# A change to a kernel

A Trainium2 kernel in raw Bass. Each change is traced through the code before it is run; then its result is given, and at the end why.

## The inputs

From the reference program:

~~~python
D_MODEL = 1024
BATCH = 1
SEQ = 256
DEPTH = 2
D_FF = 2816
N_NORMS = 6
EPS = 1e-6
HEAD_DIM = 64
CONV_CH = 512
CONV_K = 31
SWA_HQ = 8
SWA_HKV = 2
SWA_G = SWA_HQ // SWA_HKV
WINDOW = 128
BLK = 128
FOX_H = 16
AB_IN = 2 * CONV_CH + SWA_HQ * HEAD_DIM + 2 * SWA_HKV * HEAD_DIM
AB_OUT = CONV_CH + SWA_HQ * HEAD_DIM
FOX_IN = 3 * FOX_H * HEAD_DIM + FOX_H
FOX_OUT = FOX_H * HEAD_DIM
NEG = -1e30
CHUNK = 64
N_A_LAYERS = DEPTH // 2
N_B_LAYERS = DEPTH - N_A_LAYERS
A_HEADS = 8
A_DQK = D_MODEL // 16
A_DV = D_MODEL // 8
A_QK = A_HEADS * A_DQK
A_V = A_HEADS * A_DV
A_IN = 2 * A_QK + 2 * A_V + 2 * A_HEADS
B_HEADS = 16
B_DH = D_MODEL // B_HEADS
B_DIM = B_HEADS * B_DH
LEFT_CHUNKS = 8
BAND = (LEFT_CHUNKS + 1) * CHUNK
MAX_REL = 256
N_REL = 2 * MAX_REL + 1
D_FF_2 = -(-8 * D_MODEL // (3 * 256)) * 256
NEG_INIT = -1e30
_drawn_inputs = setup_inputs
def setup_inputs(seed=0):
    out = dict(first_inputs(seed))
    for name, value in second_inputs(seed + 1).items():
        if name != "x":
            out[name + "_2"] = value
    return out
def setup_inputs(seed=0):
    import zlib
    import numpy as np
    out = dict(_drawn_inputs(seed))
    spreads = {}
    factors = {'a_g_head_2': 4.106, 'b_rel_bias_2': 8.0, 'kv_norm_g_2': 5.711}
    for name, (base, spread) in spreads.items():
        noise = np.random.default_rng([zlib.crc32(name.encode()), seed]).standard_normal(out[name].shape)
        drawn = base * np.exp(spread * noise) if base else spread * noise
        out[name] = __import__('jax').numpy.asarray(drawn.astype(out[name].dtype))
    for name, factor in factors.items():
        out[name] = (out[name] * factor).astype(out[name].dtype)
    return out
~~~

## The kernel

This version passes the check below. Parts that the changes do not touch are left out, as marked.

~~~python
from contextlib import ExitStack
import concourse.bass as bass
from concourse import mybir
F32 = mybir.dt.float32
F32R = mybir.dt.float32r
BF16 = mybir.dt.bfloat16
ALU = mybir.AluOpType
ACT = mybir.ActivationFunctionType
AX_X = mybir.AxisListType.X
P = 128
S = 256
T = S // P
D = 1024
KB = D // P
FF = 2816
FC = 256
NC = FF // FC
PIECE = 2048
RING = 3
CH = 512
CB = CH // P
TAPS = 31
# ... lines 23 to 26 left out
TABLES = "natural_log_exp_and_others"
SILU_TABLES = "silu_and_others"
SIGMOID_TABLES = "sigmoid_and_others"
SWA, FOX, MLSTM, REL = range(4)
HEADS = {SWA: 8, FOX: 16, MLSTM: 8, REL: 16}
HEAD0 = {SWA: 0, FOX: 8, MLSTM: 24, REL: 32}
HEAD0_AUG = {FOX: 0, MLSTM: 16}
O_PAIR0 = {SWA: 0, FOX: 4, REL: 12}
O_BLOCK = {SWA: 4, FOX: 0, REL: 0}
GATES = {FOX: 0, MLSTM: 2}
# ... lines 37 to 43 stand in the diff
        nonlocal piece
        steps.append(dict(kind=kind, piece=piece, n=n_pieces, **more))
        piece += n_pieces
    def ffn(index, pre_g, post_g, block):
        add("pre", g=pre_g)
        add("ffn", 2 * NC + NC, index=index, block=block)
        add("post", g=post_g, scale=0.5)
# ... lines 51 to 115 left out
def program(nc, A, out):
# ... lines 117 to 121 left out
    with ExitStack() as ctx:
        def sb(name, shape, dt=F32):
            return ctx.enter_context(nc.sbuf_tensor(name, shape, dt))
        def sem(name):
            return ctx.enter_context(nc.semaphore(name))
        raw = [sb(f"raw{i}", [P, PIECE]) for i in range(RING)]
        w_hi = [sb(f"w_hi{i}", [P, PIECE], F32R) for i in range(RING)]
        w_lo = [sb(f"w_lo{i}", [P, PIECE], F32R) for i in range(RING)]
# ... lines 130 to 132 left out
        xt_hi = sb("xt_hi", [P, KB, S], F32R)
        xt_lo = sb("xt_lo", [P, KB, S], F32R)
# ... lines 135 to 137 left out
        rstd = sb("rstd", [P, T])
        pssq = sb("pssq", [P, T])
        plnv = sb("plnv", [P, T])
        prstd = sb("prstd", [P, T])
        epst = sb("epst", [P, 1])
        eps4t = sb("eps4t", [P, 1])
# ... lines 144 to 152 stand in the diff
        flip = sb("flip", [P, P])
        mean_w = sb("mean_w", [P, P])
        ident_b = sb("ident_b", [P, P], BF16)
        causal_b = sb("causal_b", [P, P], BF16)
        chunk_b = sb("chunk_b", [P, P], BF16)
# ... lines 158 to 192 left out
        prob = [shared[:, i * 3 * P:(i + 1) * 3 * P] for i in range(3)]
        prob_t = [shared[:, i * 3 * P:(i + 1) * 3 * P] for i in range(3, 5)]
# ... lines 195 to 198 left out
        em = sb("em", [P, 48, T])
        rmass = sb("rmass", [P, 48, T])
        hs_ms = sb("hs_ms", [P, T, 8])
        hs_r = sb("hs_r", [P, T, 8])
        ps = ctx.enter_context(nc.psum_tensor("ps", [P, 8, 512], F32))
# ... lines 204 to 210 stand in the diff
        hi_made = sem("hi_made")
        lo_made = sem("lo_made")
        piece_used = sem("piece_used")
        x_landed = [sem(f"x_landed{t}") for t in range(T)]
        small_landed = sem("small_landed")
# ... lines 216 to 219 left out
        consts_made = sem("consts_made")
        dve_step = sem("dve_step")
        act_step = sem("act_step")
        rstd_made = sem("rstd_made")
        xn_made = sem("xn_made")
        prstd_made = sem("prstd_made")
        normed_y = sem("normed_y")
        x_added = sem("x_added")
        turned = sem("turned")
# ... lines 229 to 236 stand in the diff
        ht_hi_made = sem("ht_hi_made")
        ht_lo_made = sem("ht_lo_made")
        gates_made = sem("gates_made")
        proj_read = sem("proj_read")
# ... lines 241 to 285 left out
        def proj_source(s):
# ... lines 287 to 289 left out
            part, at = what[0], int(what[1])
# ... lines 291 to 320 left out
        def _(sp):
            def piece(p, pairs, more=0):
                slot = p % RING
                if p >= RING or not isinstance(more, int):
                    split_sem, count = lo_count(p - RING)
                    sp.wait_ge(split_sem, count + more)
                for dst, src in pairs(raw[slot]):
                    sp.dma_start(dst, src).then_inc(raw_landed[slot], 16)
            def gate_up(wg, wu, c, half):
                def pairs(r):
                    v = r[:, :].rearrange("p (k n) -> p k n", k=4)
                    return [(v[:, :, 0:FC], rows(wg, half * 512, 4, c * FC, FC)),
                            (v[:, :, FC:2 * FC], rows(wu, half * 512, 4, c * FC, FC))]
                return pairs
            def down(wd, c):
                def pairs(r):
                    v = r[:, :].rearrange("p (k n) -> p k n", k=2)
                    return [(v[:, k, :], wd[bass.ds(c * FC + k * P, P), :]) for k in range(2)]
                return pairs
# ... lines 340 to 350 left out
            for s in steps:
                p = s["piece"]
                if s["kind"] == "ffn":
# ... lines 354 to 358 left out
                    def chunk(c, q, more=0):
# ... lines 360 to 385 left out
        def _(pool):
            def spread(v, n=P):
                return v.partition_broadcast(n)
            def gate_columns(m):
                pool.dma_start(zw[:, :, :], rows(IN_W[m], 0, KB, IN_COL[m, "z"], 16)).then_inc(zw_landed, 16)
# ... lines 391 to 393 left out
            def const(ins):
                nonlocal n_const
                n_const += 1
                ins.then_inc(consts_made, 1)
            def select(m, pattern, base, mult, fill, op=ALU.not_equal):
                pool.wait_ge(consts_made, n_const)
# ... lines 400 to 405 left out
            def gain_load(u):
                s = gained[u]
                if u >= 2:
                    last = gained[u - 2]
                    if last["kind"] == "post":
                        pool.wait_ge(normed_y, 4 * (last["at_normed"] + 1))
# ... lines 412 to 437 left out
            pool.wait_ge(consts_made, n_const)
            const(nc.gpsimd.memset(row_b[0:96, :], 1.0))
            pool.wait_ge(consts_made, n_const)
            for group in range(3):
                const(nc.gpsimd.memset(row_a[32 * group:32 * group + 16, :], 1.0))
                pool.wait_ge(consts_made, n_const)
                const(nc.gpsimd.memset(row_b[32 * group:32 * group + 16, :], 0.0))
                pool.wait_ge(consts_made, n_const)
            const(nc.gpsimd.iota(dist[:, :], pattern=[[-1, S]], base=P, channel_multiplier=1,
                                 allow_small_or_imprecise_dtypes=True))
            for h in range(8):
                pool.wait_ge(consts_made, n_const)
# ... lines 450 to 458 left out
            def lo(p):
                slot = p % RING
                pool.wait_ge(hi_made, p + 1)
                nc.gpsimd.tensor_tensor(w_lo[slot][:, :], raw[slot][:, :], w_hi[slot][:, :].bitcast(F32),
                                        ALU.subtract).then_inc(lo_pool, 1)
# ... lines 464 to 470 left out
            for u, s in enumerate(gained):
# ... lines 472 to 476 left out
                if u + 2 < len(gained):
                    ahead = gained[u + 2]
                    if ahead.get("loads") == MLSTM:
# ... lines 480 to 482 left out
                        pool.wait_ge(x_added, 4 * ahead["post"]["at"])
# ... lines 484 to 495 left out
        def _(act):
# ... lines 497 to 504 left out
            def hi(p, more=0, more_landed=0):
                slot = p % RING
                act.wait_ge(raw_landed[slot], landed(p) + more_landed)
                if p >= RING or not isinstance(more, int):
                    act.wait_ge(piece_used, p - RING + 1 + more)
                nc.scalar.copy(w_hi[slot][:, :], raw[slot][:, :]).then_inc(hi_made, 1)
            hi_upto, hi_skip = next_splits(hi)
            def root(src, ln, dst, eps_tile, made):
# ... lines 513 to 515 left out
                nc.scalar.activation(dst, ln, ACT.Exp, scale=-0.5).then_inc(made, 1)
            def post_square(s, t):
                if s["g"] is None:
                    return
                if t == 0:
                    act.wait_ge(y_tile0, s["y"] + 1)
                else:
                    act.wait_ge(piece_used, s["piece"])
# ... lines 524 to 531 left out
            def pre_square(s, t):
                if s["post"]:
                    act.wait_ge(x_added, 4 * s["post"]["at"] + 2 * t + 2)
# ... lines 535 to 540 left out
            def turn(s, *groups):
                for g in groups:
                    t, half, bank = group_place(s, g)
                    act.wait_ge(turned, 4 * s["turn"] + g + 1)
                    nc.scalar.copy(xt_hi[:, 4 * half:4 * half + 4, t * P:(t + 1) * P],
                                   ps[:, bank, :].rearrange("p (k n) -> p k n", k=4)).then_inc(xt_hi_made, 1)
            def norms(s):
                if s.get("loads") in (FOX, MLSTM):
                    act.wait_ge(zw_landed, 32 * (1 + (s["loads"] == MLSTM)))
                    nc.scalar.copy(zw_hi[:, :, :], zw[:, :, :]).then_inc(zw_split, 1)
# ... lines 551 to 571 left out
                elif steps[steps.index(s) + 1]["mixer"] == SWA:
# ... lines 573 to 579 left out
                    hi_upto(p + RING - 1)
                else:
                    post_square(post, 0)
                    hi_upto(p + 1)
                    pre_square(s, 0)
                    post_square(post, 1)
                    turn(s, 0, 1)
                    pre_square(s, 1)
                    turn(s, 2, 3)
# ... lines 589 to 624 stand in the diff
                last = s["piece"] + s["n"] - 1
                if what == "a0":
                    act.wait_ge(conv_turned, 1)
                    nc.scalar.copy(conv_cols[:, :, :],
                                   ps[:, 7, 0:CB * (TAPS + 3)].rearrange("p (b n) -> p b n", b=CB))\
                        .then_inc(conv_ready, 1)
                if what in ("a0", "o0"):
                    nc.scalar.preload_act_table_set(SIGMOID_TABLES)
                if s["n"] == 2:
                    hi_upto(last + RING - 1)
                if s["n"]:
                    act.wait_ge(piece_used, last + 1)
                if form == "feature":
                    blocks = ps[:, b0:b0 + 4, 0:S]
                    if what[0] == "a":
                        at = 2 * int(what[1])
# ... lines 641 to 643 left out
                    elif what[0] == "k":
                        at = 4 * int(what[1])
# ... lines 646 to 653 left out
                    else:
                        at = 8 * int(what[1])
# ... lines 656 to 658 left out
                elif form == "token":
                    at = 512 * int(what[1])
# ... lines 661 to 684 left out
            def mix(s):
                m = s["mixer"]
                H = HEADS[m]
                for i in range(H + 3):
                    n = HEAD0[m] + i
                    if i < H:
                        bank = i % (2 if m == MLSTM else 4)
# ... lines 692 to 694 left out
                        if m == SWA:
                            nc.scalar.activation(em[:, n, :], ntop[:, n, :], ACT.Exp, bias=sinks[:, i:i + 1])
                        for q in range(T):
                            cols = slice(P * q, P * q + P * (q + 1))
                            sums = {} if m == MLSTM else dict(accum_out=mass[:, n, q:q + 1])
                            done = nc.scalar.activation(prob[i % 3][:, cols], ps[:, bank, cols], ACT.Exp,
                                                        bias=ntop[:, n, q:q + 1], **sums)
                        done.then_inc(prob_made, 1)
                    if m == SWA and 0 <= i - 1 < H:
                        act.wait_ge(rmass_made, n)
                        for q in range(T):
                            cols = slice(P * q, P * q + P * (q + 1))
                            pr = prob[(i - 1) % 3][:, cols]
                            done = nc.scalar.activation(pr, pr, ACT.Copy, scale=rmass[:, n - 1, q:q + 1])
                        done.then_inc(prob_normed, 1)
# ... lines 710 to 716 stand in the diff
                    j = i - 3
                    if m == MLSTM and j >= 0:
                        head_squares(j, n - 3)
                    if m == MLSTM and i == H:
                        turn(s, 0, 1)
                    if m != MLSTM and j > 0 and j % 2:
                        act.wait_ge(o_made, n - 3 + 1)
                        nc.scalar.copy(xt_hi[:, O_BLOCK[m] + j // 2, :], ps[:, 6 + (j // 2) % 2, 0:S])\
                            .then_inc(o_hi_made, 1)
                if m == SWA:
                    hi_upto(s["piece"] + RING)
                    twos = [slice(2 * g, 2 * g + 2) for g in range(2)]
                    for g, two in enumerate(twos):
# ... lines 730 to 737 left out
                    for g, two in enumerate(twos):
                        act.wait_ge(conv_normed, g + 1)
                        for b in (2 * g, 2 * g + 1):
                            link(nc.scalar.activation(a_sq[:, b, :], a_in[:, b, :], ACT.Silu,
                                                      bias=conv_cols[:, b, TAPS + 2:TAPS + 3],
                                                      scale=conv_cols[:, b, TAPS + 1:TAPS + 2]))
                        linked()
                        nc.scalar.copy(xt_hi[:, two, :], a_sq[:, two, :]).then_inc(conv_hi, 1)
# ... lines 746 to 748 left out
            def head_squares(j, n):
# ... lines 750 to 760 left out
                if j % 4 == 3:
                    act.wait_ge(hs_sq, j + 1)
                    four = slice(j - 3, j + 1)
                    link(nc.scalar.activation(hs_ms[:, :, four], hs_ms[:, :, four], ACT.Ln, bias=epst[:, 0:1],
                                              scale=1.0 / P))
# ... lines 766 to 772 left out
            act.wait_ge(consts_made, 4)
# ... lines 774 to 790 left out
        def _(dve):
# ... lines 792 to 799 left out
            def lo(p, more=0):
                if p in pool_pieces:
                    return
                slot = p % RING
                dve.wait_ge(hi_made, p + 1 + more)
                nc.vector.tensor_tensor(w_lo[slot][:, :], raw[slot][:, :], w_hi[slot][:, :].bitcast(F32),
                                        ALU.subtract).then_inc(lo_made, 1)
# ... lines 807 to 811 left out
            def post_half(s, t, half):
                y, xh = ps[:, 2 * t + half, :], half_cols(x, t, half)
                if s["g"] is None:
                    if t == 0:
                        dve.wait_ge(y_tile0, s["y"] + 1)
                    else:
                        dve.wait_ge(piece_used, s["piece"])
# ... lines 819 to 822 left out
                nc.vector.scalar_tensor_tensor(out=half_cols(xn, t, half), in0=y, scalar=prstd[:, t:t + 1],
                                               in1=g[:, half * 512:(half + 1) * 512],
                                               op0=ALU.mult, op1=ALU.mult).then_inc(normed_y, 1)
                dve.wait_ge(normed_y, 4 * s["at_normed"] + 2 * t + half + 1)
                nc.vector.tensor_tensor(xh, xh, half_cols(xn, t, half), ALU.add).then_inc(x_added, 1)
            def pre_half(s, t, half):
                g = use_gain(s)[:, half * 512:(half + 1) * 512]
                if s["kind"] != "again":
                    if s["post"]:
                        dve.wait_ge(x_added, 4 * s["post"]["at"] + 2 * t + half + 1)
# ... lines 833 to 836 left out
                else:
                    dve.wait_ge(rstd_made, T * (s["stat"] + 1) - (T - 1 - t if s["kind"] != "again" else 0))
# ... lines 839 to 848 left out
            def turn(s, *groups):
                for g in groups:
                    t, half, bank = group_place(s, g)
                    dve.wait_ge(xt_hi_made, 4 * s["turn"] + g + 1)
                    place = (slice(None), slice(4 * half, 4 * half + 4), slice(t * P, (t + 1) * P))
                    nc.vector.tensor_tensor(xt_lo[place], ps[:, bank, :].rearrange("p (k n) -> p k n", k=4),
                                            xt_hi[place].bitcast(F32), ALU.subtract).then_inc(xt_lo_made, 1)
            def norms(s):
                if s.get("loads") in (FOX, MLSTM):
                    dve.wait_ge(zw_split, 2 * (s["loads"] == MLSTM) + 1)
                    nc.vector.tensor_tensor(zw_lo[:, :, :], zw[:, :, :], zw_hi[:, :, :].bitcast(F32),
                                            ALU.subtract).then_inc(zw_split, 1)
# ... lines 861 to 893 left out
                    if again["kind"] == "again":
                        dve.wait_ge(turned, 4 * (s["turn"] + 1))
                        for t in range(T):
                            pre_tile(again, t)
# ... lines 898 to 931 stand in the diff
                for j in range(first, last):
                    for b in range(b0, b0 + 2):
                        if j == 0:
                            ins = nc.vector.tensor_scalar(acc[:, b, :], a_pad[:, b, 0:S], conv_cols[:, b, 0:1],
                                                          conv_cols[:, b, TAPS:TAPS + 1], ALU.mult, ALU.add)
                        else:
                            dve.wait_ge(conv_made, n0 + 2 * j + (b - b0) - 1)
                            ins = nc.vector.scalar_tensor_tensor(
                                out=acc[:, b, :], in0=a_pad[:, b, j:j + S], scalar=conv_cols[:, b, j:j + 1],
                                in1=acc[:, b, :], op0=ALU.mult, op1=ALU.add)
                        ins.then_inc(conv_made, 1)
            def proj(s):
                m, form, what = s["mixer"], s["form"], s["what"]
                last = s["piece"] + s["n"] - 1
                lo_upto(last + RING - (steps[steps.index(s) + 1]["kind"] != "proj"))
                if what[0] == "a":
                    group = int(what[1])
                    dve.wait_ge(proj_read, s["chunk"] + 1)
                    two = slice(2 * group, 2 * group + 2)
                    nc.vector.tensor_tensor(a_pad[:, two, TAPS - 1:], a_in[:, two, :], a_gate[:, two, :],
                                            ALU.mult).then_inc(a_made, 1)
# ... lines 953 to 960 left out
                if form == "gates":
                    base = LF_STEPS * (m == MLSTM)
                    dve.wait_ge(proj_read, s["chunk"] + 1)
# ... lines 964 to 968 left out
                    nc.vector.scalar_tensor_tensor(out=z_neg[:, :, :], in0=z[:, :, :], scalar=-1.0, in1=z[:, :, :],
                                                   op0=ALU.mult, op1=ALU.min).then_inc(lf_step, 1)
# ... lines 971 to 988 left out
                if form == "sums":
                    dve.wait_ge(proj_read, s["chunk"] + 1)
# ... lines 991 to 1008 left out
                if what in ("o0", "o1"):
                    dve.wait_ge(proj_read, s["chunk"] + 1)
                    at = 512 * int(what[1])
# ... lines 1012 to 1016 left out
            def head_bias(m, i):
                nc.vector.tensor_scalar(aug_h[i % 2][:, :], aug_q[:, :], head_rows[:, i:i + 1], None,
                                        ALU.mult).then_inc(aug_made, 1)
            def mix(s):
                m = s["mixer"]
                H = HEADS[m]
                for i in range(H + 3):
                    n = HEAD0[m] + i
                    if i < H:
                        bank = i % (2 if m == MLSTM else 4)
                        dve.wait_ge(scores_made, n + 1)
                        nc.vector.reduce_max(top[:, n, 0:1], ps[:, bank, 0:P], AX_X)
                        link(nc.vector.reduce_max(top[:, n, 1:2], ps[:, bank, P:3 * P], AX_X))
                        linked()
                        if m == SWA:
                            ins = nc.vector.tensor_scalar(ntop[:, n, :], top[:, n, :], sinks[:, i:i + 1], -1.0,
                                                          ALU.max, ALU.mult)
                        else:
                            ins = nc.vector.tensor_scalar(ntop[:, n, :], top[:, n, :], -1.0, None, ALU.mult)
                        ins.then_inc(top_made, 1)
                        if m in (FOX, MLSTM) and i + 2 < H:
                            head_bias(m, i + 2)
                    if 0 <= i - 1 < H:
# ... lines 1040 to 1046 stand in the diff
                    j = i - 3
                    if m == MLSTM and j >= 0:
                        dve.wait_ge(o_made, n - 3 + 1)
                        for t in range(T):
                            nc.vector.scalar_tensor_tensor(
                                out=xn[:, t, j * P:(j + 1) * P], in0=ps[:, 6 + j % 2, t * P:(t + 1) * P],
                                scalar=rmass[:, n - 3, t:t + 1], in1=o_gate[:, t, j * P:(j + 1) * P],
                                op0=ALU.mult, op1=ALU.mult).then_inc(hs_made, 1)
                        if j == 4:
                            gated(0)
                        if i == H:
                            turn(s, 0, 1)
                    elif m != MLSTM and j > 0 and j % 2:
                        dve.wait_ge(o_hi_made, O_PAIR0[m] + j // 2 + 1)
                        kb = O_BLOCK[m] + j // 2
                        nc.vector.tensor_tensor(xt_lo[:, kb, :], ps[:, 6 + (j // 2) % 2, 0:S],
                                                xt_hi[:, kb, :].bitcast(F32), ALU.subtract).then_inc(o_lo_made, 1)
# ... lines 1064 to 1068 left out
            def gated(half):
                dve.wait_ge(hs_made, T * 4 * (half + 1))
                dve.wait_ge(hs_rstd, half + 1)
                for t in range(T):
                    by_head = half_cols(xn, t, half).rearrange("p (h n) -> p h n", h=4)
                    r = hs_r[:, t, 4 * half:4 * half + 4].unsqueeze(2).to_broadcast([P, 4, P])
                    nc.vector.tensor_tensor(by_head, by_head, r, ALU.mult).then_inc(hs_gated, 1)
            def normalise(m, i, n):
                dve.wait_ge(prob_made, n + 1)
                pr = prob[i % 3]
                if m == MLSTM:
                    for q in range(T):
                        cols = slice(P * q, P * q + P * (q + 1))
# ... lines 1082 to 1104 left out
                for q in range(T):
                    cols = slice(P * q, P * q + P * (q + 1))
                    ins = nc.vector.tensor_scalar(pr[:, cols], pr[:, cols], rmass[:, n, q:q + 1], None, ALU.mult)
                ins.then_inc(prob_normed, 1)
            def conv_end():
# ... lines 1110 to 1122 left out
                for g, two in enumerate(twos):
                    dve.wait_ge(conv_hi, g + 1)
                    nc.vector.tensor_tensor(xt_lo[:, two, :], a_sq[:, two, :], xt_hi[:, two, :].bitcast(F32),
                                            ALU.subtract).then_inc(conv_lo, 1)
            for s in steps:
                k = s["kind"]
                if k in ("pre", "final"):
                    if k == "pre" and s["stat"] == 1:
                        dve.wait_ge(consts_made, N_CONST)
# ... lines 1132 to 1144 left out
        def _(pe):
            def three(o, xh, xl, wh, wl, start, stop, stands="x"):
                for n, (a, b) in enumerate(((xh, wh), (xl, wh), (xh, wl))):
                    if stands == "w":
                        a, b = b, a
                    ins = nc.tensor.matmul(o, a, b, start=start and n == 0, stop=stop and n == 2)
                return ins
            def split(p, more=0):
                made, count = lo_count(p)
                pe.wait_ge(made, count + more)
            def x_blocks(kb, t):
                place = (slice(None), kb, slice(t * P, (t + 1) * P))
                return xt_hi[place], xt_lo[place]
            def turn(s, *groups):
                for g in groups:
                    t, half, bank = group_place(s, g)
                    if s["kind"] == "mix":
                        pe.wait_ge(hs_gated, g + 1)
                    else:
                        pe.wait_ge(xn_made, 4 * s["at"] + g + 1)
# ... lines 1165 to 1169 left out
            def half_product(o, p, half, t, ends=(0, KB - 1)):
                w = [v[p % RING] for v in (w_hi, w_lo)]
                for k in range(4):
                    kb = 4 * half + k
                    cols = slice(512 * k, 512 * (k + 1))
                    ins = three(o, *x_blocks(kb, t), w[0][:, cols], w[1][:, cols], kb == ends[0], kb == ends[1])
                return ins
            def first_product(s, banks, tile0):
                p, pre = s["piece"], steps[steps.index(s) - 1]
                turn_at = 4 * s["after_turn"]
                for g in range(4):
                    t, half = g // 2, g % 2
                    pe.wait_ge(xt_lo_made, turn_at + g + 1)
                    if t == 0:
                        split(p + half)
                    ins = half_product(ps[:, banks[t], :], p + half, half, t)
                    if t == 1:
                        ins.then_inc(piece_used, 1)
                    elif half == 1 and tile0:
                        ins.then_inc(gu_tile0, 1)
                    if t == 0:
# ... lines 1191 to 1258 stand in the diff
                    pe.wait_ge(proj_read, s["chunk"] - 1)
                if what == "v0":
                    first_product(s, (b0, b0 + 1), False)
                    return
                pe.wait_ge(xt_lo_made, 4 * (s["after_turn"] + 1))
                if what == "a0":
                    pe.wait_ge(small_landed, 16 * 5)
                    for b in range(CB):
                        ins = nc.tensor.transpose(ps[:, 7, b * (TAPS + 3):(b + 1) * (TAPS + 3)],
                                                  conv_rows[:, b * P:(b + 1) * P], ident[0:TAPS + 3, 0:TAPS + 3])
# ... lines 1269 to 1278 left out
                elif form == "sums":
                    pe.wait_ge(lf_made, 1 + (m == MLSTM))
                    last = m != MLSTM
# ... lines 1282 to 1290 left out
                elif form == "both":
                    split(p)
                    slot = p % RING
# ... lines 1294 to 1301 left out
                    ins.then_inc(piece_used, 1)
                else:
                    for half in range(2):
                        slot = (p + half) % RING
                        split(p + half)
                        for k in range(4):
                            kb = 4 * half + k
                            ends = (kb == 0, kb == KB - 1)
                            cols = slice(512 * k, 512 * (k + 1))
# ... lines 1311 to 1319 left out
                        ins.then_inc(piece_used, 1)
            def scores(m, i, n):
                H = HEADS[m]
                bank = i % (2 if m == MLSTM else 4)
                qk_bank = 2 + i % 2 if m == MLSTM else bank
                slot = i if m != SWA else 2 * (i % 4) + i // 4
                kb = {SWA: 0}.get(m, i // 2)
# ... lines 1327 to 1355 left out
            def mix(s):
                m = s["mixer"]
                H = HEADS[m]
                pe.wait_ge(proj_read, chunks_before(s) - (m != SWA))
                if m == REL:
                    pe.wait_ge(rel_landed, 16)
                for i in range(H + 3):
# ... lines 1363 to 1366 left out
                    if j >= 0:
                        pe.wait_ge(prob_t_made, n - 3 + 1)
                        seg = lambda g: prob_t[j % 2][:, g * P:(g + 1) * P]
                        if m == MLSTM:
# ... lines 1371 to 1373 left out
                            bank = ps[:, 6 + j % 2, :]
# ... lines 1375 to 1377 left out
                        else:
# ... lines 1379 to 1383 left out
                            bank = ps[r, 6 + (j // 2) % 2, :]
# ... lines 1385 to 1399 left out
                    if m == MLSTM and i == H:
                        pe.wait_ge(prob_made, HEAD0[m] + H)
# ... lines 1402 to 1424 left out
            def out_piece(s, n, tiles=range(T)):
# ... lines 1426 to 1429 left out
                if t == T - 1:
                    ins.then_inc(piece_used, 1)
# ... lines 1432 to 1487 left out
~~~

## The check

Each version is built for the chip and then run in the instruction-level simulator with its race detector on. The run must end, and the outputs must be finite and agree with the reference within bounds. A version can fail by a data race, a semaphore race, a deadlock, NaN or inf, wrong values, a read of memory that it has not written, or a refusal by the build. The simulator fills memory that was never written with NaN and refuses most reads of bytes that still belong to an earlier tile.

## Change 1, to the kernel above

~~~diff
--- before.py
+++ after.py
@@ -37,7 +37,8 @@
 LF_STEPS = 4
 MAX_REL_1 = 256
 N_CONST = 47
-TAPS_AT = (7, 0, 0, 2, 2, 2, 2, 1, 2, 2, 2, 2)
+N_ONES = 5
+TAPS_AT = (5, 0, 1, 2, 2, 2, 2, 2, 2, 2, 2, 2)
 def plan():
     steps, piece = [], 0
     def add(kind, n_pieces=0, **more):
@@ -144,9 +145,10 @@
         shared = sb("shared", [P, 5 * 3 * P])
         sg, hid = (shared[:, i * T * FC:(i + 1) * T * FC].rearrange("p (t n) -> p t n", t=T)
                    for i in range(2))
-        ht_hi = sb("ht_hi", [P, 2, S], F32R)
-        ht_lo = sb("ht_lo", [P, 2, S], F32R)
-        ht_last = [sb(f"ht_last{i}", [P, 2, S], F32R) for i in range(2)]
+        r_diag = shared[:, 2 * T * FC:2 * T * FC + S].rearrange("p (t n) -> p t n", t=T)
+        ht_hi = [sb(f"ht_hi{i}", [P, 2, S], F32R) for i in range(2)]
+        ht_lo = [sb(f"ht_lo{i}", [P, 2, S], F32R) for i in range(2)]
+        r_row = sb("r_row", [P, S])
         ident = sb("ident", [P, P])
         ones = sb("ones", [P, P])
         upper = sb("upper", [P, P])
@@ -204,7 +206,7 @@
         y_bank = lambda t: ps[:, 2 * t:2 * t + 2, :]
         GU_BANKS = {0: (4, 6), 1: (5, 7)}
         GU_LOOP = (4, 5)
-        HT_FIRST, HT_BANK = 3, 7
+        HT_BANK, R_BANK = 3, 2
         def half_cols(v, t, half):
             return v[:, t, half * 512:(half + 1) * 512]
         raw_landed = [sem(f"raw_landed{i}") for i in range(RING)]
@@ -229,8 +231,13 @@
         xt_hi_made = sem("xt_hi_made")
         xt_lo_made = sem("xt_lo_made")
         gu_tile0 = sem("gu_tile0")
+        gate_scaled = sem("gate_scaled")
+        up_scaled = sem("up_scaled")
         silu_made = sem("silu_made")
         hid_made = sem("hid_made")
+        r_diag_made = sem("r_diag_made")
+        r_row_turned = sem("r_row_turned")
+        r_row_made = sem("r_row_made")
         y_tile0 = sem("y_tile0")
         lo_pool = sem("lo_pool")
         ht_turned = sem("ht_turned")
@@ -589,36 +596,38 @@
                     hi_upto(p + RING - 1)
             def ffn(s):
                 f, p = s["index"], s["piece"]
-                def silu(chunk, waits, banks=GU_LOOP):
-                    for t in range(T):
-                        act.wait_ge(*waits[t])
-                        if banks == GU_BANKS[0]:
-                            act.wait_ge(rstd_made, T * s["stat"] + t + 1)
-                        nc.scalar.activation(sg[:, t, :], ps[:, banks[t], 0:FC], ACT.Silu,
-                                             scale=rstd[:, t:t + 1]).then_inc(silu_made, 1)
-                def hidden(chunk, dst=ht_hi, bank=HT_BANK):
-                    act.wait_ge(ht_turned, f * NC + chunk + 1)
-                    nc.scalar.copy(dst[:, :, :], ps[:, bank, :].rearrange("p (k n) -> p k n", k=2))\
-                        .then_inc(ht_hi_made, 1)
-                def chunk_(c, more=0, more_landed=0, banks=GU_LOOP, ht_bank=HT_BANK):
-                    silu(c, [(piece_used, p + 4 + more)] * 2, banks)
-                    hi(p + 6, more, more_landed)
-                    hi(p + 7, more, more_landed)
-                    hidden(c, bank=ht_bank)
-                    hi(p + 8, more, more_landed)
-                silu(0, [(gu_tile0, f + 1), (piece_used, p + 2)], GU_BANKS[0])
+                def hidden_hi(src, dst):
+                    nc.scalar.copy(dst[:, :, :], src).then_inc(ht_hi_made, 1)
+                def chunk_(c, odd, more=0, more_landed=0, pieces=True):
+                    act.wait_ge(gate_scaled, (NC - 1) * f + c)
+                    nc.scalar.activation(sg[:, :, :], sg[:, :, :], ACT.Silu).then_inc(silu_made, 1)
+                    if pieces:
+                        hi(p + 6, more, more_landed)
+                    act.wait_ge(hid_made, (NC + 1) * f + 1 + c)
+                    hidden_hi(hid[:, :, :], ht_hi[odd])
+                    if pieces:
+                        hi(p + 7, more, more_landed)
+                        hi(p + 8, more, more_landed)
+                for t, used in enumerate(((gu_tile0, f + 1), (piece_used, p + 2))):
+                    act.wait_ge(*used)
+                    act.wait_ge(rstd_made, T * s["stat"] + t + 1)
+                    nc.scalar.activation(sg[:, t, :], ps[:, GU_BANKS[0][t], 0:FC], ACT.Silu,
+                                         scale=rstd[:, t:t + 1]).then_inc(silu_made, 1)
                 hi(p + 3)
                 hi(p + 4)
-                hidden(0, bank=HT_FIRST)
+                act.wait_ge(r_row_turned, f + 1)
+                nc.scalar.copy(r_row[:, :], ps[:, R_BANK, 0:S]).then_inc(r_row_made, 1)
+                act.wait_ge(ht_turned, f + 1)
+                hidden_hi(ps[:, HT_BANK, :].rearrange("p (k n) -> p k n", k=2), ht_hi[0])
                 hi(p + 5)
-                chunk_(1, banks=GU_BANKS[1])
-                with act.Fori(3, NC) as c:
-                    chunk_(c - 1, 3 * (c - 2), 32 * (c - 2))
+                chunk_(1, 1)
+                with act.Fori(2, NC - 1, 2) as c:
+                    chunk_(c, 0, 3 * (c - 1), 32 * (c - 1))
+                    chunk_(c + 1, 1, 3 * c, 32 * c)
+                chunk_(NC - 1, 0, pieces=False)
+                nc.scalar.preload_act_table_set(TABLES)
                 end = p + 3 * NC
                 hi_skip(end)
-                silu(NC - 1, [(piece_used, end - 2)] * 2)
-                nc.scalar.preload_act_table_set(TABLES)
-                hidden(NC - 1, ht_last[0])
                 hi_upto(end)
             def proj(s):
                 m, form, what, b0 = s["mixer"], s["form"], s["what"], half_of(s)
@@ -710,7 +719,7 @@
                     if 0 <= i - 2 < H:
                         act.wait_ge(prob_turned, n - 2 + 1)
                         nc.scalar.copy(prob_t[i % 2][:, :], ps[:, 4 + i % 2, 0:3 * P]).then_inc(prob_t_made, 1)
-                    if i == (H + 2 if m == SWA else H):
+                    if i == {SWA: H + 2, MLSTM: H + 1}.get(m, H):
                         hi_upto(s["piece"] + RING - 1)
                     if i == (H + 2 if m == MLSTM else H + 1) and m != SWA:
                         hi_upto(s["piece"] + RING)
@@ -898,34 +907,49 @@
                 lo_upto(p + RING - 1)
             def ffn(s):
                 f, p = s["index"], s["piece"]
-                def hidden(at, banks=GU_LOOP):
-                    for t in range(T):
-                        dve.wait_ge(silu_made, at + t + 1)
-                        nc.vector.scalar_tensor_tensor(out=hid[:, t, :], in0=ps[:, banks[t], FC:2 * FC],
-                                                       scalar=rstd[:, t:t + 1], in1=sg[:, t, :],
-                                                       op0=ALU.mult, op1=ALU.mult).then_inc(hid_made, 1)
-                def rest(chunk, parts=(ht_hi, ht_lo), bank=HT_BANK):
-                    dve.wait_ge(ht_hi_made, f * NC + chunk + 1)
-                    nc.vector.tensor_tensor(parts[1][:, :, :], ps[:, bank, :].rearrange("p (k n) -> p k n", k=2),
-                                            parts[0][:, :, :].bitcast(F32), ALU.subtract).then_inc(ht_lo_made, 1)
-                def chunk_(c, more=0, banks=GU_LOOP):
-                    hidden(T * f * NC + T * c, banks)
-                    lo(p + 6, more)
-                    lo(p + 7, more)
-                    rest(c)
-                    lo(p + 8, more)
-                hidden(T * f * NC, GU_BANKS[0])
+                def hidden_lo(src, odd):
+                    nc.vector.tensor_tensor(ht_lo[odd][:, :, :], src, ht_hi[odd][:, :, :].bitcast(F32),
+                                            ALU.subtract).then_inc(ht_lo_made, 1)
+                r_wide = r_row[:, :].rearrange("p (k n) -> p k n", k=1).to_broadcast([P, 2, S])
+                def chunk_(c, odd, more=0, pieces=True, banks=GU_LOOP):
+                    wide = lambda bank: ps[:, bank, :].rearrange("p (k n) -> p k n", k=2)
+                    used = p + 4 + more if pieces else p + 3 * NC - 2
+                    dve.wait_ge(piece_used, used)
+                    nc.vector.tensor_tensor(sg[:, :, :], wide(banks[0]), r_wide, ALU.mult).then_inc(gate_scaled, 1)
+                    dve.wait_ge(ht_lo_made, NC * f + c)
+                    nc.vector.tensor_tensor(hid[:, :, :], wide(banks[1]), r_wide, ALU.mult).then_inc(up_scaled, 1)
+                    if pieces:
+                        lo(p + 6, more)
+                    dve.wait_ge(silu_made, (NC + 1) * f + 1 + c)
+                    dve.wait_ge(up_scaled, (NC - 1) * f + c)
+                    nc.vector.tensor_tensor(hid[:, :, :], hid[:, :, :], sg[:, :, :], ALU.mult).then_inc(hid_made, 1)
+                    if pieces:
+                        lo(p + 7, more)
+                    dve.wait_ge(ht_hi_made, NC * f + c + 1)
+                    hidden_lo(hid[:, :, :], odd)
+                    if pieces:
+                        lo(p + 8, more)
+                for t in range(T):
+                    dve.wait_ge(silu_made, (NC + 1) * f + t + 1)
+                    nc.vector.scalar_tensor_tensor(out=hid[:, t, :], in0=ps[:, GU_BANKS[0][t], FC:2 * FC],
+                                                   scalar=rstd[:, t:t + 1], in1=sg[:, t, :],
+                                                   op0=ALU.mult, op1=ALU.mult).then_inc(hid_made, 1)
+                for t in range(T):
+                    ins = nc.vector.tensor_scalar(r_diag[:, t, :], ident[:, :], rstd[:, t:t + 1], None, ALU.mult)
+                ins.then_inc(r_diag_made, 1)
                 lo(p + 3)
                 lo(p + 4)
-                rest(0, bank=HT_FIRST)
+                dve.wait_ge(ht_hi_made, NC * f + 1)
+                hidden_lo(ps[:, HT_BANK, :].rearrange("p (k n) -> p k n", k=2), 0)
                 lo(p + 5)
-                chunk_(1, banks=GU_BANKS[1])
-                with dve.Fori(3, NC) as c:
-                    chunk_(c - 1, 3 * (c - 2))
+                dve.wait_ge(r_row_made, f + 1)
+                chunk_(1, 1, banks=GU_BANKS[1])
+                with dve.Fori(2, NC - 1, 2) as c:
+                    chunk_(c, 0, 3 * (c - 1))
+                    chunk_(c + 1, 1, 3 * c)
+                chunk_(NC - 1, 0, pieces=False)
                 end = p + 3 * NC
                 lo_skip(end)
-                hidden(T * (f * NC + NC - 1))
-                rest(NC - 1, ht_last)
                 lo_upto(end)
             def taps(group, first, last):
                 n0, b0 = 2 * TAPS * group, 2 * group
@@ -1040,7 +1064,7 @@
                         normalise(m, i - 1, n - 1)
                     if m == SWA:
                         taps(1, sum(TAPS_AT[:i + 1]), sum(TAPS_AT[:i + 2]))
-                    if i == (H + 2 if m == SWA else H):
+                    if i == {SWA: H + 2, MLSTM: H + 1}.get(m, H):
                         lo_upto(s["piece"] + RING - 1)
                     if i == (H + 2 if m == MLSTM else H + 1) and m != SWA:
                         lo_upto(s["piece"] + RING)
@@ -1191,68 +1215,75 @@
                         turn(pre, 2 + half)
             def ffn(s):
                 f, p = s["index"], s["piece"]
-                def gate_up(q, more=0, banks=GU_LOOP):
+                def gate_up(q, more=0, banks=GU_LOOP, between=lambda: None):
                     for half in range(2):
                         slot = (q + half) % RING
                         split(q + half, more)
                         for k in range(4):
-                            cols = slice(512 * k, 512 * (k + 1))
-                            for t in range(T):
-                                ins = three(ps[:, banks[t], :], *x_blocks(4 * half + k, t), w_hi[slot][:, cols],
-                                            w_lo[slot][:, cols], (half, k) == (0, 0), (half, k) == (1, 3))
+                            kb = 4 * half + k
+                            for b in range(4):
+                                cols = slice(512 * k + b * P, 512 * k + (b + 1) * P)
+                                o = ps[:, banks[b // 2], (b % 2) * S:(b % 2 + 1) * S]
+                                ins = three(o, xt_hi[:, kb, :], xt_lo[:, kb, :], w_hi[slot][:, cols],
+                                            w_lo[slot][:, cols], (kb, b % 2) == (0, 0),
+                                            (kb, b % 2) == (KB - 1, 1), stands="w")
                         ins.then_inc(piece_used, 1)
-                        yield
-                def turn_hidden(chunk, bank=HT_BANK):
-                    pe.wait_ge(hid_made, T * (f * NC + chunk) + T)
-                    for k in range(2):
-                        for t in range(T):
-                            ins = nc.tensor.transpose(ps[:, bank, k * S + t * P:k * S + (t + 1) * P],
-                                                      hid[:, t, k * P:(k + 1) * P], ident[:, :])
-                    ins.then_inc(ht_turned, 1)
-                def down_block(q, k, t, start=False, stop=False, hidden=(ht_hi, ht_lo)):
+                        if half == 0:
+                            between()
+                def down_block(q, k, t, odd, start=False, stop=False):
                     for n in range(2):
                         cols = slice(k * D + n * 512, k * D + (n + 1) * 512)
                         h = (slice(None), k, slice(t * P, (t + 1) * P))
-                        ins = three(ps[:, 2 * t + n, :], hidden[0][h], hidden[1][h], w_hi[q % RING][:, cols],
+                        ins = three(ps[:, 2 * t + n, :], ht_hi[odd][h], ht_lo[odd][h], w_hi[q % RING][:, cols],
                                     w_lo[q % RING][:, cols], start and k == 0, stop and k == 1)
                     return ins
-                def down(chunk, q, more=0, start=False):
+                def down(chunk, q, odd, more=0, start=False):
                     pe.wait_ge(ht_lo_made, f * NC + chunk + 1)
                     split(q, more)
                     for k in range(2):
                         for t in range(T):
-                            ins = down_block(q, k, t, start)
+                            ins = down_block(q, k, t, odd, start)
                     ins.then_inc(piece_used, 1)
-                def last_downs(q):
-                    pe.wait_ge(ht_lo_made, f * NC + NC - 1)
-                    split(q)
-                    down_block(q, 0, 0)
-                    down_block(q, 1, 0)
-                    turn_hidden(NC - 1)
-                    down_block(q, 0, 1)
-                    pe.wait_ge(ht_lo_made, f * NC + NC)
-                    split(q + 1)
-                    down_block(q + 1, 0, 0, hidden=ht_last)
-                    down_block(q + 1, 1, 0, stop=True, hidden=ht_last).then_inc(y_tile0, 1)
-                    down_block(q, 1, 1).then_inc(piece_used, 1)
-                    down_block(q + 1, 0, 1, hidden=ht_last)
-                    down_block(q + 1, 1, 1, stop=True, hidden=ht_last).then_inc(piece_used, 1)
-                def step(chunk, q, more=0, start=False, last=False):
-                    if not start:
-                        pe.wait_ge(hid_made, T * (f * NC + chunk))
-                    halves = gate_up(q, more, GU_BANKS[1] if start else GU_LOOP)
-                    next(halves)
-                    turn_hidden(chunk - 1, HT_FIRST if start else HT_BANK)
-                    next(halves)
-                    if last:
-                        last_downs(q + 2)
-                    else:
-                        down(chunk - 1, q + 2, more, start)
+                def step(c, q, odd, more=0):
+                    pe.wait_ge(up_scaled, (NC - 1) * f + c - 1)
+                    gate_up(q, more)
+                    down(c - 1, q + 2, 1 - odd, more)
+                def rows_between():
+                    pe.wait_ge(hid_made, (NC + 1) * f + T)
+                    for k in range(2):
+                        for t in range(T):
+                            ins = nc.tensor.transpose(ps[:, HT_BANK, k * S + t * P:k * S + (t + 1) * P],
+                                                      hid[:, t, k * P:(k + 1) * P], ident[:, :])
+                    ins.then_inc(ht_turned, 1)
+                    pe.wait_ge(r_diag_made, f + 1)
+                    for t in range(T):
+                        ins = nc.tensor.matmul(ps[:, R_BANK, t * P:(t + 1) * P], ones[:, :], r_diag[:, t, :],
+                                               start=True, stop=True)
+                    ins.then_inc(r_row_turned, 1)
+                if f == 0:
+                    pe.wait_ge(consts_made, N_ONES)
                 first_product(s, GU_BANKS[0], True)
-                step(1, p + 2, start=True)
-                with pe.Fori(2, NC - 1) as c:
-                    step(c, p + 5, 3 * (c - 2))
-                step(NC - 1, p + 5 + 3 * (NC - 3), last=True)
+                gate_up(p + 2, banks=GU_BANKS[1], between=rows_between)
+                pe.wait_ge(r_row_made, f + 1)
+                down(0, p + 4, 0, start=True)
+                with pe.Fori(2, NC - 1, 2) as c:
+                    step(c, p + 5, 0, 3 * (c - 2))
+                    step(c + 1, p + 5, 1, 3 * (c - 1))
+                q = p + 3 * NC - 2
+                pe.wait_ge(up_scaled, (NC - 1) * f + NC - 2)
+                gate_up(q - 2)
+                pe.wait_ge(ht_lo_made, f * NC + NC - 1)
+                split(q)
+                down_block(q, 0, 0, 1)
+                down_block(q, 1, 0, 1)
+                down_block(q, 0, 1, 1)
+                pe.wait_ge(ht_lo_made, f * NC + NC)
+                split(q + 1)
+                down_block(q + 1, 0, 0, 0)
+                down_block(q + 1, 1, 0, 0, stop=True).then_inc(y_tile0, 1)
+                down_block(q, 1, 1, 1).then_inc(piece_used, 1)
+                down_block(q + 1, 0, 1, 0)
+                down_block(q + 1, 1, 1, 0, stop=True).then_inc(piece_used, 1)
             def proj(s):
                 m, form, what, b0, p = s["mixer"], s["form"], s["what"], half_of(s), s["piece"]
                 if s["chunk"] >= 2:
~~~

### Trace

1. The diff, in order.
 - Constants: `N_ONES = 5` is new; `TAPS_AT` is redistributed.
 - SBUF: `r_diag` is a view of `shared`; `ht_hi` and `ht_lo` become pairs; `ht_last` goes; `r_row` [P, S] is new.
 - PSUM names: `HT_BANK, R_BANK = 3, 2`.
 - Semaphores: `gate_scaled`, `up_scaled`, `r_diag_made`, `r_row_turned` and `r_row_made` are new.
 - ACT `ffn`: chunk 0 keeps a Silu per tile; later chunks run one in-place Silu on `sg` and copy `hid` to `ht_hi[odd]`.
 - `mix` on ACT and DVE: for MLSTM one `upto` call moves from i == H to H + 1.
 - DVE `ffn`: chunk 0 builds `hid` per tile and then `r_diag`; later chunks scale gate into `sg`, scale up into `hid`, multiply, and take the low part.
 - PE `ffn`: from chunk 1 the weights are stationary, so hidden values come out feature-major; the per-chunk transposes go, with their waits on `hid_made`.

2. Taps and space. Old `TAPS_AT`: 7 + 0 + 0 + 8 + 1 + 8 = 24. New: 5 + 0 + 1 + 18 = 24, again twelve entries. The four old `ht` tiles take 8 KiB per partition, as do the four new ones; `r_row` adds 1 KiB. `r_diag` covers columns 1024 to 1279 of `shared`, which has 1920, clear of `sg` (0 to 511) and `hid` (512 to 1023). These close.

3. Piece numbers, NC = 11. Chunk 0 uses p, p+1; chunk 1 p+2, p+3; down 0 p+4; chunk 2 p+5, p+6; down 1 p+7; chunk 10 p+29, p+30; down 9 p+31; down 10 p+32. ACT and DVE split p+6 to p+8 in chunk 1 and, with `more` = 24, p+30 to p+32 in chunk 9. The DVE wait `used = p + 4 + more` is p+4 for chunk 1, p+7 for chunk 2 and p+31 for chunk 10, each exactly the end of that chunk's gate/up. The piece counts agree.

4. PSUM in `gate_up`. For kb = 0, block b = 0 starts its bank and b = 1 goes to columns 256 to 511 without start. Could the second block add to stale data? The Trainium skill's PSUM page says that a starting matmul clears the written-bits of its whole bank over the quadrants written, so b = 1 overwrites. Chunk 1 uses banks 5 and 7, the loop 4 and 5; PE waits `up_scaled >= 10f + c - 1` before rewriting, and each ffn makes ten increments (chunks 1 to 10). That wait holds the bank reuse.

5. The row broadcast. `ones` times a diagonal puts rstd[n] in every partition of `r_row`. PE writes banks 2 and 3 in `rows_between`; ACT reads bank 2 and increments `r_row_made`, and PE waits for that before `down(0, ...)`. Bank 3 is read by ACT and then DVE, whose `ht_lo_made` gates the same `down`. Those two banks are protected. Whether the fifth constant is `ones` stands in left-out lines, so nothing is taken from it. DVE's read of `ident` follows PE's transposes with it through `turned`, `xt_hi_made` and later waits.

6. Counting `silu_made`. Chunk 0 on ACT runs `for t, used in enumerate(...)`, with `.then_inc(silu_made, 1)` inside: two increments. Chunks 1 to 10 add one each. The total per ffn is 12 = NC + 1, so the base `(NC + 1) * f` is right. For f = 0, chunk 1's Silu brings the value to 3, chunk 2's to 4, chunk 10's to 12. DVE waits `dve.wait_ge(silu_made, (NC + 1) * f + 1 + c)`: 2 for chunk 1, 3 for chunk 2, 11 for chunk 10. Each is one short, and chunk 1's is met by chunk 0 alone.

7. Does another wait order Silu before the multiply? In chunk 1 DVE runs `lo(p + 6, more)` between them, which waits `hi_made >= p + 7`; ACT issues `hi(p + 6)` behind its Silu, and the skill calls ScalarE's queue strict FIFO, so where DVE handles that piece the chain supplies the order. Where the piece is in `pool_pieces`, `lo` returns at once and nothing does. In chunk 10, `pieces=False` removes both `hi` and `lo`. There DVE scales the gate, scales up, waits `silu_made >= 12f + 11` (chunk 9's value) and `up_scaled`, its own semaphore, then reads `sg`; ACT's Silu rewrites `sg` in place after `gate_scaled`. Nothing orders that read with that write.

8. Counting `hid_made`. Chunk 0 on DVE increments inside `for t in range(T)`: two. Each later chunk adds one at its multiply, so chunk 1 reaches 3 and chunk 10 reaches 12. ACT waits `act.wait_ge(hid_made, (NC + 1) * f + 1 + c)`: 2 for chunk 1, already true when PE has passed `hid_made >= 12f + T`. ACT then runs `hidden_hi(hid[:, :, :], ht_hi[odd])`.

9. Is ACT's read of `hid` in chunk 1 held otherwise? ACT's order is the wait on `gate_scaled >= 1`, Silu, `hi(p + 6)`, the short wait, the copy. `gate_scaled` fires before DVE's up scaling and multiply. `hi(p + 6)` waits on landed bytes and `piece_used >= p + 4`, already met when DVE scaled the gate. No ACT wait names `up_scaled`. So the copy of `hid` runs unordered against DVE's `hid = up * r` and against `hid *= sg`. In chunk 2 the wait is 3, chunk 1's multiply, and the same holds for every later chunk. By contrast `ht_hi_made >= NC * f + c + 1` and `ht_lo_made >= NC * f + c` count correctly, since those have one increment per chunk.

10. Reuse of buffers. `ht_hi[odd]` is rewritten two chunks later: chunk 2 rewrites slot 0, and chunk 0's down piece p+4 lies below the p+7 that DVE awaits before chunk 2's gate scaling. ACT follows through `gate_scaled`. That closes.

11. Weighing. The counts of two semaphores treat chunk 0 as one increment where it makes two. ACT's read of `hid` against DVE's writes in chunk 1 of the first ffn has no ordering on any schedule, and the unordered pair on `sg` comes at the latest in chunk 10. No cycle of waits arises, because the thresholds are too low rather than too high. Wrong values could follow, but the race detector should report the unordered accesses to `hid` first.

Verdict before the run: it fails with a data race (chance of passing: 4 in 100).

### Result

The version failed with a data race.

~~~text
RaceCondition: Single-core race (core 0)
READ(shared) without proper synchronization with prior op WRITE(shared) which is DVE instruction #21, but this READ is only synchronized with DVE instructions through #20.
Prior Instruction I-2567 : DVE TensorTensor wait:S[ht_lo_made]>=1 out=[dt.float32@shared_set+512:[[1920, 128], [1, 512]]] in=[dt.float32@ps_set+3584:[[4096, 128], [1, 512]], dt.float32@r_row_set:[[256, 128], [0, 2], [1, 256]]] op=AluOpType.mult  update:S[up_scaled]++1
Current Instruction I-903 : ACT TensorCopy wait:S[hid_made]>=2 out=[dt.float32r@ht_hi1_set:[[512, 128], [1, 512]]] in=[dt.float32@shared_set+512:[[1920, 128], [1, 512]]]  update:S[ht_hi_made]++1
~~~

## Why change 1 failed

Another version passed the same check. Against the failing version:

~~~diff
--- before.py
+++ after.py
@@ -603,7 +603,7 @@
                     nc.scalar.activation(sg[:, :, :], sg[:, :, :], ACT.Silu).then_inc(silu_made, 1)
                     if pieces:
                         hi(p + 6, more, more_landed)
-                    act.wait_ge(hid_made, (NC + 1) * f + 1 + c)
+                    act.wait_ge(hid_made, (NC + 1) * f + 2 + c)
                     hidden_hi(hid[:, :, :], ht_hi[odd])
                     if pieces:
                         hi(p + 7, more, more_landed)
@@ -920,7 +920,7 @@
                     nc.vector.tensor_tensor(hid[:, :, :], wide(banks[1]), r_wide, ALU.mult).then_inc(up_scaled, 1)
                     if pieces:
                         lo(p + 6, more)
-                    dve.wait_ge(silu_made, (NC + 1) * f + 1 + c)
+                    dve.wait_ge(silu_made, (NC + 1) * f + 2 + c)
                     dve.wait_ge(up_scaled, (NC - 1) * f + c)
                     nc.vector.tensor_tensor(hid[:, :, :], hid[:, :, :], sg[:, :, :], ALU.mult).then_inc(hid_made, 1)
                     if pieces:
~~~

Chunk 0 increments `hid_made` and `silu_made` twice each, once per tile in the `for t` loops; every later chunk increments each once. After chunk c the counts are 12f + 2 + c, but `act.wait_ge(hid_made, (NC + 1) * f + 1 + c)` asks for one less. For f = 0, c = 1 that is 2, the value in the message, already reached by chunk 0. ACT's copy of `hid` into `ht_hi[1]` can then run while DVE still writes `hid`. The message names the first such writer, the up scaling with `update:S[up_scaled]++1`; ACT is synchronized only through the DVE instruction before it, likely the gate scaling that `gate_scaled` reports.

The repair's `+ 2 + c` in the ACT wait asks for 3, which only chunk 1's multiply supplies, and so orders the copy after both writes. The same edit to the `silu_made` wait makes DVE wait for this chunk's Silu. Both cure the order rather than hide it.

The deciding rule is in the code: where no other wait supplies the order, a wait on the producer's semaphore must ask for at least the count its own producer brings. The skill says engines run in parallel and synchronize only through semaphores, so a chip could copy chunk 0's old values, or values not yet multiplied by `sg`, too (not run).

The trace in hindsight. The forecast was right. Steps 8 and 9 decided it: two increments from chunk 0, a wait of 2, and no ACT wait on `up_scaled`; the message shows exactly that wait and that pair. Step 6 found the same shortfall in `silu_made`, and step 7 its exposure in chunk 10; the message does not report that pair, but the passing version corrects the wait. Step 5 left open whether `ones` is among the first five constants, on left-out lines; the passing version keeps `N_ONES` unchanged, so under this check that doubt is settled. Step 7's remark on `pool_pieces` also rests on left-out lines and was stated conditionally.

To carry over. When a change makes a first iteration increment a semaphore once per tile and later ones once per chunk, count the increments by hand and check that each wait's threshold equals the value after its own producer, not one before.
